# A change to a kernel

A Trainium2 kernel in raw Bass. Each change is traced through the code before it is run; then its result is given, and at the end why.

## The inputs

From the reference program:

~~~python
D_MODEL = 1024
BATCH = 1
SEQ = 1024
DEPTH = 1
CHUNK = 64
Q_BLOCK = 128
SB_HEAD_DIM = 64
SB_HEADS = (D_MODEL // 2) // SB_HEAD_DIM
SB_WIDTH = SB_HEADS * SB_HEAD_DIM
GLA_HEADS = 4
GLA_DV = (D_MODEL // 2) // GLA_HEADS
GLA_DK = GLA_DV // 2
GLA_VWIDTH = GLA_HEADS * GLA_DV
GLA_KWIDTH = GLA_HEADS * GLA_DK
GLA_GATE_RANK = 16
GLA_TAU = 16.0
MIX_WIDTH = SB_WIDTH + GLA_VWIDTH
D_FF = 2816
CONV_WIDTH = 3
N_MOD = 6
EPS = 1e-6
IN_SPLITS = (SB_WIDTH, SB_WIDTH, SB_WIDTH,
             GLA_KWIDTH, GLA_KWIDTH, GLA_VWIDTH,
             GLA_VWIDTH, GLA_GATE_RANK)
IN_WIDTH = sum(IN_SPLITS)
HEAD_DIM = 64
SWA_HEADS = 8
SWA_KV_HEADS = 2
SWA_WINDOW = 128
DSA_HEADS = 8
DSA_KV_RANK = 128
IDX_HEADS = 8
IDX_DIM = 64
IDX_TOPK_MAX = 256
DSA_QBLOCK = 128
REL_BUCKETS = 32
REL_MAX_DIST = 128
N_SELF_HEADS = SWA_HEADS + DSA_HEADS
MEM_LEN = 256
MEM_HEADS = 4
MEM_HEAD_DIM = D_MODEL // MEM_HEADS
D_FF_2 = 4 * D_MODEL
DN_ALPHA = (2.0 * DEPTH) ** 0.25
LN_EPS = 1e-5
def setup_inputs(seed=0):
    out = dict(first_inputs(seed))
    for name, value in second_inputs(seed + 1).items():
        if name != "x":
            out[name + "_2"] = value
    return out
def setup_inputs(seed=0):
    import zlib
    import numpy as np
    out = dict(_drawn_inputs(seed))
    spreads = {}
    factors = {'g_gla_out': 6.221,
     'g_norm2': 3.825,
     'b_conv': 7.446,
     'ln_emb_b_2': 4.741,
     'b_in_2': 8.0,
     'swa_sinks_2': 59.432,
     'dsa_kv_norm_g_2': 8.0,
     'idx_k_ln_g_2': 8.0,
     'idx_k_ln_b_2': 8.0,
     'b_o_2': 6.518,
     'ln1_b_2': 5.226,
     'xa_bq_2': 64.0,
     'xa_bkv_2': 8.0,
     'xa_bo_2': 6.676,
     'ln2_b_2': 5.478,
     'b_up_2': 8.0,
     'b_down_2': 8.0,
     'ln3_b_2': 5.589}
    for name, (base, spread) in spreads.items():
        noise = np.random.default_rng([zlib.crc32(name.encode()), seed]).standard_normal(out[name].shape)
        drawn = base * np.exp(spread * noise) if base else spread * noise
        out[name] = __import__('jax').numpy.asarray(drawn.astype(out[name].dtype))
    for name, factor in factors.items():
        out[name] = (out[name] * factor).astype(out[name].dtype)
    return out
~~~

## The kernel

This version passes the check below. Parts that the changes do not touch are left out, as marked.

~~~python
from contextlib import ExitStack
import numpy as np
import concourse.bass as bass
from concourse import mybir
from concourse.alu_op_type import AluOpType as ALU
F = mybir.dt.float32
R = mybir.dt.float32r
U32 = mybir.dt.uint32
I32 = mybir.dt.int32
BF = mybir.dt.bfloat16
ACT = mybir.ActivationFunctionType
AX = mybir.AxisListType.X
ds = bass.ds
P = 128
S = 1024
D = 1024
NT = S // P
KT = D // P
CW = 256
NEG = -1e30
# ... lines 21 to 23 left out
SB_HEADS, HD = 8, 64
# ... lines 25 to 32 left out
TOPK = 256
# ... lines 34 to 37 left out
    def __init__(self, nc, ctx, dram):
        self.nc, self.ctx, self.dram = nc, ctx, dram
        self.named, self.used_sems = {}, []
        self.psum = ctx.enter_context(nc.psum_tensor("psum", [P, 8 * 512], F))
        self.bank = [self.psum[:, 512 * b:512 * b + 512] for b in range(8)]
        self.x = self.sb(ctx, "residual", [P, NT, D])
        self.ident = self.sb(ctx, "ident", [P, P])
        self.stats = self.sb(ctx, "x_stats", [P, NT, 12])
        self.w_raw = [self.sb(ctx, f"w_raw{s}", [P, KT * CW]) for s in range(2)]
        self.w_hl_at = nc.sbuf_base
        self.w_hl = [self.sb(ctx, f"w_hl{s}", [P, 2, KT * CW], R) for s in range(2)]
        self.w_hi, self.w_lo = ([w[:, part, :] for w in self.w_hl] for part in range(2))
        names = ("w_loaded", "w_hi_done", "w_ready", "lin_mm", "lin_evac", "lin_stored")
        self.wsem = {n: [self.sem(f"{n}{s}") for s in range(2)] for n in names}
        self.wbase = {n: [0, 0] for n in names}
        self.next_slot = 0
        self.used_sems = []
    def sb(self, ctx, name, shape, dt=F):
        self.named[name] = self.named.get(name, 0) + 1
        if self.named[name] > 1:
            name = f"{name}_{self.named[name]}"
        return ctx.enter_context(self.nc.sbuf_tensor(name, shape, dt))
    def over(self, name, shape, dt, offset):
        self.named[name] = self.named.get(name, 0) + 1
        return self.nc.alloc_sbuf_tensor_at(f"{name}_{self.named[name]}", shape, dt, offset=offset)
    def w_hl_offset(self, s, part, n):
        return self.w_hl_at + 4 * ((2 * s + part) * KT * CW + n)
    def sem(self, name):
        handle = self.nc.alloc_semaphore(name=name)
        self.used_sems.append(handle)
        return handle
# ... lines 69 to 80 left out
        return self.nc.dram_tensor(name, shape, F, kind="Internal").ap()
# ... lines 82 to 94 left out
    made, rel_in, rel_mm, rel_out = (k.sem(x) for x in ("ident_made", "rel_in", "rel_mm", "rel_out"))
# ... lines 96 to 130 left out
    def __init__(self, k, c, keep):
        d = self.d = k.dram
        self.k, self.n = k, 6 * KT
        self.acc = k.sb(keep, "ada_acc", [P, self.n])
        self.turned_rows = k.sb(keep, "ada_rows", [4 * KT, P])
        self.crow = k.sb(c, "ada_c", [P, D])
        self.ring = [k.sb(c, f"ada_w{s}", [P, D]) for s in range(self.RING)]
        self.bias = k.sb(c, "ada_b", [P, self.n])
        self.gains = k.sb(c, "ada_g", [P, 2 * KT])
        self.c_in, self.small_in, self.c_ready, self.one_added = (
            k.sem("ada_" + x) for x in ("c_in", "small_in", "c_ready", "one_added"))
        self.loaded = [k.sem(f"ada_loaded{s}") for s in range(self.RING)]
        self.prod, self.summed = k.sem("ada_prod"), k.sem("ada_summed")
# ... lines 144 to 147 left out
    def load(self, e, n):
        reached(e, self.summed, n - self.RING + 1)
        e.dma_start(self.ring[n % self.RING][:, :], self.d["w_ada"][n, :, :]).then_inc(self.loaded[n % self.RING], 16)
# ... lines 151 to 166 left out
        sem = lambda x: k.sem(f"n1_{x}")
# ... lines 168 to 173 left out
        mv = k.sb(c, "n1_mv", [P, NT, 2])
# ... lines 175 to 177 left out
        sc = k.sb(c, "n1_scale", [P, KT])
# ... lines 179 to 278 left out
    def __init__(self, k, w, n, kind, hh=None, hl=None, width=CW, tokens=S, banks=None, first_slot=None, halves_first=False):
        self.k, self.w, self.n, self.kind, self.hh, self.hl = k, w, n, kind, hh, hl
        self.width, self.tokens = width, tokens
        self.banks = (2 * tokens // S if tokens == S else 0) * 2 if kind == "T" else tokens // (2 * P)
        if tokens < S:
            self.banks = 1
        self.banks = banks or self.banks
        self.base = {name: list(v) for name, v in k.wbase.items()}
        self.early_done = {"load": 0, "hi": 0, "lo": 0}
        self.s0 = self.first_slot = k.next_slot if first_slot is None else first_slot
        k.next_slot = self.s0 ^ n % 2
        self.halves_first, self.begun = halves_first, {}
        self.uses = [0, 0]
        for s in range(2):
            uses = self.uses[s] = (n + 1 - (s ^ self.s0)) // 2
            for name, step in (("w_loaded", 16), ("w_hi_done", 1), ("w_ready", 1), ("lin_mm", self.banks),
                               ("lin_evac", self.banks)):
                k.wbase[name][s] += step * uses
# ... lines 297 to 311 left out
    def load(self, sp, c, i, s):
        if not self.own("load", c):
            return
        sp.wait_ge(*self.at("w_ready", s, i))
        sp.dma_start(self.k.w_raw[s][:, 0:KT * self.width], self.w[c, :, :]).then_inc(self.k.wsem["w_loaded"][s], 16)
# ... lines 317 to 379 left out
    def early_products(self, pe, hh, hl, b, ch=0):
# ... lines 381 to 398 left out
def project(k, name, lin, dst, bias=None, ahead=None, mods=None, turns=None, mod_rows=None, mod_stored=None):
# ... lines 400 to 574 left out
def residual_norm(k, name, src, lin, kind, gain, shift, hh, hl, ahead, gate=None, gate_row=None, bias=None, before=None, aside=None,
                  aside_done=None, y_at=None):
# ... lines 577 to 580 left out
        sem = lambda x: k.sem(f"{name}_{x}")
# ... lines 582 to 591 left out
        mv = k.sb(c, f"{name}_mv", [P, NT, 2])
# ... lines 593 to 820 left out
    def __init__(self, k, uses, w_up, w_down):
        self.k, self.uses, self.first = k, uses, (w_up[0, :, :], w_up[1, :, :])
        self.first_slot, self.begun = 0, 0
        self.up_mm = k.nc.alloc_semaphore(name=f"up_mm_{uses[0]}_{uses[1]}")
        self.early_done = {"load": 0, "hi": 0, "lo": 0}
        self.base = {name: list(v) for name, v in k.wbase.items()}
        for s in range(2):
            k.wbase["w_loaded"][s] += 16 * uses[s]
            k.wbase["w_hi_done"][s] += uses[s]
            k.wbase["w_ready"][s] += uses[s]
# ... lines 831 to 845 left out
    def load(self, sp, s, use, src):
        if self.own("load", s, use):
            sp.wait_ge(*self.at("w_ready", s, use))
            sp.dma_start(self.k.w_raw[s][:, :], src).then_inc(self.k.wsem["w_loaded"][s], 16)
# ... lines 850 to 861 left out
def up_products(k, pe, hh, hl, mm, slot=0, banks=range(4)):
    w_hi, w_lo = k.w_hi[slot], k.w_lo[slot]
    for b in banks:
        f, half = b % 2, b // 2
# ... lines 866 to 875 left out
    tile, half = out // 2, out % 2
# ... lines 877 to 888 left out
        sem = lambda n: k.sem("ffn1_" + n)
# ... lines 890 to 902 left out
        mv = k.sb(c, "ffn1_mv", [P, NT, 2])
# ... lines 904 to 917 left out
        conv_in, padded, up_out, conved, silued, prod, mult, a_hi_done, a_lo_done, dn_mm, dn_out, w_gated = (
            sem(n) for n in ("conv_in", "padded", "up_out", "conved", "silued", "prod", "mult",
                             "a_hi", "a_lo", "dn_mm", "dn_out", "w_gated"))
# ... lines 921 to 1262 left out
        sem = lambda n: k.sem("ffn2_" + n)
# ... lines 1264 to 1274 left out
        mv = k.sb(c, "ffn2_mv", [P, NT, 2])
# ... lines 1276 to 1460 left out
def reached(e, sem, value):
    if not isinstance(value, int) or value > 0:
        e.wait_ge(sem, value)
# ... lines 1464 to 1466 left out
        sem = lambda n: k.sem("sb_" + n)
        q = k.sb(c, "sb_q", [P, S])
        q_split = [k.sb(c, f"sb_q_split{s}", [P, S], R) for s in range(2)]
        kk, k_lo = [], []
# ... lines 1471 to 1474 left out
        k_hi = [k.sb(c, f"sb_k_hi{s}", [P, S], R) for s in range(2)]
# ... lines 1476 to 1486 left out
        made = sem("limit_made")
# ... lines 1488 to 1494 left out
        LATE = 4
# ... lines 1496 to 1499 left out
                def load(h):
                    s = h % 2
                    reached(sp, out, NT * (h - 1))
                    for r in range(2):
                        sp.dma_start(kk[s][r * HD:(r + 1) * HD, :],
                                     qkT[(SB_HEADS + h) * HD:(SB_HEADS + h + 1) * HD, :]).then_inc(loaded[s], 16)
                    reached(sp, los, 2 * h - 1)
                    for r in range(2):
                        sp.dma_start(q[r * HD:(r + 1) * HD, :], qkT[h * HD:(h + 1) * HD, :]).then_inc(loaded[s], 16)
# ... lines 1509 to 1686 left out
def gla(k, gqT, pn, gf, w_fg, b_fg, g_out, mix, ahead=None):
# ... lines 1688 to 1690 left out
    with ExitStack() as c:
        sem = lambda n: k.sem("gla_" + n)
        qT = k.sb(c, "gla_qT", [P, 2, S])
# ... lines 1694 to 1726 left out
        with nc.Block() as block:
# ... lines 1728 to 1813 left out
            def _(act):
# ... lines 1815 to 1828 left out
                act.activation(decay[:, :, :], TOT[:, 0:2 * NC].rearrange("p (a b) -> p a b", a=2), ACT.Exp,
                               scale=1.0 / GATE_TAU).then_inc(decay_done, 1)
# ... lines 1831 to 1902 left out
    return hot
# ... lines 1904 to 1931 stand in the diff
        (v_in, sink_in, made, k_rounded, k_split, q_rounded, q_split_done, z_done, logit, maxed, shifted, sunk, p_done,
         e_done, turned, pT_done, pv, den, rden, out) = (
            sem(n) for n in ("v_in", "sink_in", "made", "k_rounded", "k_split", "q_rounded", "q_split", "z", "logit",
# ... lines 1935 to 1937 left out
        vs = lambda u: k.bank[6 + u % 2][:, 0:QT * (HD + 1)].rearrange("p (i d) -> p i d", d=HD + 1)
        tiles = lambda u: range(QT * (u % 2), QT * (u % 2) + QT)
        with nc.Block() as block:
            @block.sync
# ... lines 1942 to 1964 stand in the diff
                    sp.wait_ge(out, 2 * (h + 1))
                    sp.dma_start(mix[:, h * HD:(h + 1) * HD].rearrange("(i p) d -> p i d", p=P),
# ... lines 1967 to 1969 left out
            @block.gpsimd
# ... lines 1971 to 1992 stand in the diff
            def _(pe):
# ... lines 1994 to 2001 stand in the diff
                        lo = 0 if i else P
                        for part in (k_hi, k_lo):
                            mm = pe.matmul(zs(u)[:, j, lo:2 * P], q_split[h % 2][:, i * P:(i + 1) * P],
# ... lines 2005 to 2007 left out
                def turn_p(u):
                    pe.wait_ge(p_done, QT * (u + 1))
# ... lines 2010 to 2024 left out
                    mm.then_inc(pv, 1)
# ... lines 2026 to 2037 stand in the diff
                    act.wait_ge(shifted, u + 1)
                    for j, i in enumerate(tiles(u)):
# ... lines 2040 to 2042 left out
                    act.wait_ge(sunk, u + 1)
# ... lines 2044 to 2049 stand in the diff
                    lo = 0 if u % 2 else 1
# ... lines 2051 to 2071 stand in the diff
                        lo = P if u % 2 == 0 and a == 0 else 0
                        dve.scalar_tensor_tensor(
# ... lines 2074 to 2081 stand in the diff
                    dve.wait_ge(shifted, u + 1)
                    dve.tensor_scalar(cols("sinkd", u), cols("shift", u), sink[:, h:h + 1], None, ALU.add)\
# ... lines 2084 to 2098 left out
def index_scores(k, cbT, ik_dram, iw_dram, cn, cT, iqT, ik_hi, ik_lo, iw, score, ahead=None):
    nc, d = k.nc, k.dram
    with ExitStack() as c:
        sem = lambda n: k.sem("idx_" + n)
# ... lines 2103 to 2114 left out
        mv = k.sb(c, "idx_mv", [P, NT, 2])
        q = [k.sb(c, f"idx_q{s}", [P, S]) for s in range(2)]
        q_split = [k.w_hi[s][:, 0:S] for s in range(2)]
# ... lines 2118 to 2124 left out
        q_hi, q_lo, z_done, r_done, added, masked = (sem(n) for n in ("q_hi", "q_lo", "z", "relu", "added", "masked"))
# ... lines 2126 to 2128 left out
        with nc.Block() as block:
# ... lines 2130 to 2142 left out
            def _(pe):
# ... lines 2144 to 2155 left out
                def scores(n):
                    h, i = n // NT, n % NT
                    L = (i + 1) * P
# ... lines 2159 to 2173 left out
            def _(act):
# ... lines 2175 to 2188 left out
                def round_q(n):
                    h = n // NT
                    if n % NT == 0:
                        act.wait_ge(loaded[h % 2], 32 * (h // 2 + 1))
                        reached(act, z_done, NT * (h - 1))
                        act.activation(q_split[h % 2][:, :], q[h % 2][:, :], ACT.Copy).then_inc(q_hi, 1)
                def relu(n):
                    L = (n % NT + 1) * P
# ... lines 2197 to 2208 left out
            def _(pool):
# ... lines 2210 to 2215 left out
                for i in range(NT):
                    blk = score[:, i, i * P:(i + 1) * P]
                    pool.wait_ge(added, N - NT + i + 1)
                    pool.affine_select(out=blk, in_=blk, compare_op=ALU.is_ge, fill=NEG, base=0,
                                       pattern=[[-1, P]], channel_multiplier=1).then_inc(masked, 1)
                pool.wait_ge(masked, NT)
            @block.vector
            def _(dve):
# ... lines 2224 to 2227 left out
                for i in range(NT):
                    dve.bn_aggr(mv[:, i, :], st[:, i, :]).then_inc(aggr, 1)
# ... lines 2230 to 2232 left out
                for i in range(NT):
                    dve.tensor_scalar(ik[:, i, :], ik[:, i, :], mv[:, i, 0:1], rstd[:, i:i + 1],
                                      ALU.subtract, ALU.mult).then_inc(ik_steps, 1)
# ... lines 2236 to 2256 left out
                def add(n):
                    h, i = n // NT, n % NT
                    L = (i + 1) * P
# ... lines 2260 to 2263 left out
                    else:
                        dve.wait_ge(added, n - NT + 1)
                        dve.scalar_tensor_tensor(out=score[:, i, 0:L], in0=r[n % 2][:, 0:L],
# ... lines 2267 to 2284 stand in the diff
        over = k.sb(c, "top_over", [P, na])
        sign = k.sb(c, "top_sign", [P, na])
        need = k.sb(c, "top_need", [P, n])
        minus = k.sb(c, "top_minus", [P, 1])
        hit = [k.sb(c, f"top_hit{j}", [P, S], BF) for j in range(2)]
# ... lines 2290 to 2296 stand in the diff
        step, counted, thr_set, signed, chosen, masked = (
# ... lines 2298 to 2303 stand in the diff
        mh, ml = (flat(h)[:, 0:M].rearrange("p (a m) -> p a m", a=KT) for h in (hh, hl))
# ... lines 2305 to 2310 left out
        first_v = 2 * lin_q.n + lin_k.n
        after = [(5 * (m + 1)) // 2 + 2 if m < 2 * lin_q.n else 26 + (3 * (m - 2 * lin_q.n)) // 2
                 for m in range(len(pieces))]
        with nc.Block() as block:
            @block.sync
            def _(sp):
                sp.dma_start(bq[:, :], jobs[0][2]).then_inc(bias_in, 16)
                sp.dma_start(bk[:, :], jobs[1][2]).then_inc(bias_in, 16)
                sp.dma_start(v_row[:, :], rows(b_v)).then_inc(bias_in, 16)
                def load(m):
                    if m < len(steps):
                        lin, ch, i, sl = steps[m]
                        lin.load(sp, ch, i, sl)
                load(0)
                load(1)
                for m, piece in enumerate(pieces):
# ... lines 2327 to 2329 left out
                    if piece[:4] == steps[lin_q.n] and f == 0:
# ... lines 2331 to 2336 stand in the diff
                        sp.wait_ge(*lin.at("lin_evac", sl, 4 * i + 2 * f + 2 if lin is lin_q else i + 1))
                    dst, src = jobs[(lin_q, lin_k, lin_v).index(lin)][1], stage[m % 2]
# ... lines 2339 to 2344 left out
                    else:
                        sp.dma_start(dst[:, ch * CW:(ch + 1) * CW].rearrange("(i p) n -> p i n", p=P),
# ... lines 2347 to 2352 stand in the diff
                pe.wait_ge(mem_lo, 2)
# ... lines 2354 to 2358 left out
            def _(act):
# ... lines 2360 to 2363 left out
                def count(b):
                    act.wait_ge(thr_set, b + 1)
                    for j, i in enumerate(on_act):
                        L = (i + 1) * P
                        t = nd + j
                        act.activation(signs[j][:, 0:L], score[:, i, 0:L], ACT.Sign, bias=thr_f()[:, t:t + 1],
                                       accum_out=cnt[:, t:t + 1]).then_inc(signed, 1)
# ... lines 2371 to 2377 left out
                for m, piece in enumerate(pieces):
# ... lines 2379 to 2387 left out
                    else:
                        act.wait_ge(*lin.at("lin_mm", sl, i + 1))
                        for g in range(2):
                            cols = slice(g * CW, (g + 1) * CW)
                            a = act.activation(stage[m % 2][:, cols], lin.out(sl, 0)[:, cols], ACT.Identity,
                                               bias=bk[:, 2 * ch + g:2 * ch + g + 1] if lin is lin_k else 0.0)
# ... lines 2394 to 2399 stand in the diff
                        bits_done = count_to(after[m] + 3)
                        for j in range(2):
# ... lines 2402 to 2413 stand in the diff
                    m = first_v + v
# ... lines 2415 to 2427 left out
                for j in range(2):
                    half = slice(j * KT // 2, (j + 1) * KT // 2)
                    pool.wait_ge(mem_hi, j + 1)
                    pool.tensor_tensor(ml[:, half, :], raw_half(j), mh[:, half, :].bitcast(F),
                                       ALU.subtract).then_inc(mem_lo, 1)
                for m in range(lin_q.n + 1, len(steps)):
                    lo(m)
# ... lines 2435 to 2440 stand in the diff
            @block.vector
            def _(dve):
                dve.memset(thr[:, :], 0).then_inc(thr_set, 1)
                dve.memset(minus[:, :], NEG).then_inc(step, 1)
                for t, i in enumerate(tiles):
                    goal_t = TOPK if t < nd else 2 * TOPK - (i + 1) * P
                    dve.memset(goal[:, t:t + 1], float(goal_t)).then_inc(step, 1)
# ... lines 2448 to 2454 left out
                def count(b):
                    for t, i in enumerate(on_dve):
                        L = (i + 1) * P
                        reached(dve, counted, b * nd + t - 1)
                        dve.tensor_scalar(hit[t % 2][:, 0:L], score[:, i, 0:L], thr_f()[:, t:t + 1], None, ALU.is_ge,
                                          ALU.add, accum_out=cnt[:, t:t + 1]).then_inc(counted, 1)
# ... lines 2461 to 2475 left out
                th = lambda t: kept[:, :].bitcast(F)[:, t:t + 1]
                for j, i in enumerate(on_act):
                    L, t = (i + 1) * P, nd + j
                    sc = score[:, i, 0:L]
                    chained(dve.tensor_scalar(gt[:, 0:L], sc, th(t), None, ALU.is_gt, ALU.add,
                                              accum_out=cnt[:, t:t + 1]))
# ... lines 2482 to 2485 left out
                    chained(dve.scalar_tensor_tensor(out=rank[:, 0:L], in0=sc, scalar=sign[:, j:j + 1],
                                                     in1=rank[:, 0:L], op0=ALU.mult, op1=ALU.add))
                    chained(dve.tensor_reduce(over[:, j:j + 1], rank[:, 0:L], AX, ALU.min))
# ... lines 2489 to 2512 stand in the diff
        sem = lambda n: k.sem("dsa_" + n)
# ... lines 2514 to 2516 left out
        q_split = [k.sb(c, f"dsa_q_split{s}", [P, S], R) for s in range(2)]
        at = nc.sbuf_base
        kk = [k.sb(c, f"dsa_k{s}", [P, S]) for s in range(2)]
        k_lo = [k.over(f"dsa_k_lo{s}", [P, S], R, at + 4 * S * s) for s in range(2)]
        k_hi = [k.sb(c, f"dsa_k_hi{s}", [P, S], R) for s in range(2)]
# ... lines 2522 to 2524 left out
        band = [k.sb(c, f"dsa_band{s}", [P, 2 * P]) for s in range(2)]
# ... lines 2526 to 2531 left out
        q_in = [sem(f"q_in{s}") for s in range(2)]
        band_in = [sem(f"band_in{s}") for s in range(2)]
        stored = [sem(f"stored{s}") for s in range(2)]
        (far_in, uk_in, uv_in, made, v_mm, v_done, k_mm, k_out, k_rounded, k_split, q_rounded, q_split_done, z_done,
         band_done, logit, biased, shifted, p_done, turned, pT_done, pv, rden, out) = (
            sem(n) for n in ("far_in", "uk_in", "uv_in", "made", "v_mm", "v", "k_mm", "k_out", "k_rounded", "k_split",
# ... lines 2538 to 2543 left out
        with nc.Block() as block:
            @block.sync
            def _(sp):
                for r in range(2):
                    sp.dma_start(uk[:, :, r, :], w_uk.rearrange("h c d -> c h d")).then_inc(uk_in, 16)
                def load(h):
                    s = h % 2
                    reached(sp, q_split_done, h - 1)
                    for r in range(2):
                        sp.dma_start(q[s][r * HD:(r + 1) * HD, :], qbT[h * HD:(h + 1) * HD, :]).then_inc(q_in[s], 16)
                    reached(sp, biased, NT * (h - 1))
                    sp.dma_start(band[s][:, :], bands(h)).then_inc(band_in[s], 16)
# ... lines 2556 to 2584 left out
            def _(pe):
# ... lines 2586 to 2595 left out
                def scores(n):
                    h, i = n // NT, n % NT
                    L = (i + 1) * P
# ... lines 2599 to 2637 left out
            def _(act):
# ... lines 2639 to 2649 left out
                def weights(n):
                    L = (n % NT + 1) * P
# ... lines 2652 to 2672 left out
            def _(dve):
# ... lines 2674 to 2678 left out
                def logits(n):
                    h, i = n // NT, n % NT
                    L = (i + 1) * P
# ... lines 2682 to 2711 left out
def query_memory(k, lin, hh, hl, kT_dram, v_dram, bias, after):
    nc = k.nc
    KF, H = MEM_HD // P, MEM_HEADS
    N, STEPS = H * NT, H * NT // 2
    with ExitStack() as c:
        sem = lambda n: k.sem("xa_" + n)
        q = [k.sb(c, f"xa_q{s}", [P, KF, S]) for s in range(2)]
        kT = [k.sb(c, f"xa_kT{s}", [P, KF, MEM]) for s in range(2)]
# ... lines 2720 to 2931 left out
def build(nc, d, out):
    with ExitStack() as ctx:
# ... lines 2934 to 2937 left out
        p2T = k.scratch("p2T", [1792, S])
        p2N = k.scratch("p2N", [S, 200])
        mkT = k.scratch("mkT", [D, MEM])
        mv = k.scratch("mv", [MEM, D])
        mix = k.scratch("mix", [S, D])
        bands = k.scratch("bands", [SWA_HEADS + DSA_HEADS, P, BAND])
# ... lines 2944 to 2973 left out
        with ExitStack() as c:
            low_at = nc.sbuf_base
            k.sb(c, "low", [P, NT * DC + S + NT * S])
            gate1 = k.over("gate1", [P, D], F, low_at + 32 * S + 64)
# ... lines 2978 to 2983 stand in the diff
                              gate=gate1, gate_row=mod2[0, :], ahead=ffn, aside=store_bands,
# ... lines 2985 to 2989 left out
                lin_mk, lin_mv = memory_linears(k, d["xa_wkv"])
# ... lines 2991 to 2995 left out
                with ExitStack() as c3:
                    ik_hi = k.sb(c3, "index_k_hi", [P, S], R)
                    ik_lo = k.sb(c3, "index_k_lo", [P, S], R)
                    iw = k.sb(c3, "index_w", [P, NT, DSA_HEADS])
# ... lines 3000 to 3009 stand in the diff
                             lambda h: band_of(bands, SWA_HEADS + h), d["rel_last"], mix[:, 512:1024], ahead=lin_o)
# ... lines 3011 to 3032 left out
def laid_out(i):
    i = {name: np.asarray(a) for name, a in i.items()}
    w = i["w_in"][0]
    q, kk, v, gq, gk, gv, gg, gf = np.split(w, np.cumsum([512, 512, 512, 256, 256, 512, 512]), axis=1)
    w2 = i["w_in_2"][0]
    cuts = np.cumsum([512, 128, 128, 512, 128, 512, 64])
    qa, ka, va, qb, cb, iq, ik, iw = np.split(w2, cuts, axis=1)
# ... lines 3040 to 3069 left out
def kernel(**inputs):
# ... lines 3071 to 3074 left out
    dram = {name: nc.dram_tensor(f"in_{name}", a.shape, F, kind="ExternalInput").ap() for name, a in arrays.items()}
# ... lines 3076 to 3079 left out
~~~

## The check

Each version is built for the chip and then run in the instruction-level simulator with its race detector on. The run must end, and the outputs must be finite and agree with the reference within bounds. A version can fail by a data race, a semaphore race, a deadlock, NaN or inf, wrong values, a read of memory that it has not written, or a refusal by the build. The simulator fills memory that was never written with NaN and refuses most reads of bytes that still belong to an earlier tile.

## Change 1, to the kernel above

~~~diff
--- before.py
+++ after.py
@@ -1904,28 +1904,36 @@
 def band_of(scratch, g):
     flat = scratch[g, :, :].rearrange("p y -> (p y)")
     return flat[P - 1:P - 1 + P * (BAND - 1)].rearrange("(p y) -> p y", y=BAND - 1)[:, 0:2 * P]
-def window_attention(k, qT, kT, va, bands, sinks, mix):
+def window_attention(k, qT, kT, va, bands, sinks, mix, head, score, kept):
     nc = k.nc
     with ExitStack() as c:
         sem = lambda n: k.sem("swa_" + n)
         H, QT = SWA_HEADS, NT // 2
         U = 2 * H
-        q = [k.sb(c, f"swa_q{s}", [P, S]) for s in range(2)]
-        q_split = [k.sb(c, f"swa_q_split{s}", [P, S], R) for s in range(2)]
-        kk, k_lo = [], []
-        for g in range(2):
-            at = nc.sbuf_base
-            kk.append(k.sb(c, f"swa_k{g}", [P, S]))
-            k_lo.append(k.over(f"swa_k_lo{g}", [P, S], R, at))
-        k_hi = [k.sb(c, f"swa_k_hi{g}", [P, S], R) for g in range(2)]
+        p = [k.sb(c, f"swa_p{s}", [P, QT, 2 * P]) for s in range(2)]
+        at = nc.sbuf_base
+        k.sb(c, "swa_first", [P, 4 * S])
+        k1_at = nc.sbuf_base
+        kk = [head.kk, k.sb(c, "swa_k1", [P, S])]
+        k_lo = [head.k_lo, k.over("swa_k_lo1", [P, S], R, k1_at)]
+        k_hi = [head.k_hi, k.sb(c, "swa_k_hi1", [P, S], R)]
+        q = [head.q, k.sb(c, "swa_q1", [P, S])]
+        q_split = [head.q_split, k.sb(c, "swa_q_split1", [P, S], R)]
+        band = [head.band, k.sb(c, "swa_band", [P, 4 * P])[:, 2 * P:4 * P]]
+        gt, same = (k.sb(c, f"swa_hit{j}", [P, S], BF) for j in range(2))
+        rank = k.sb(c, "swa_rank", [P, S])
+        cnt = k.sb(c, "swa_cnt", [P, len(SELECTED)])
+        need = k.sb(c, "swa_need", [P, len(SELECTED)])
+        minus = k.sb(c, "swa_minus", [P, 1])
         vv = k.sb(c, "swa_v", [P, NT, 2, HD + 1])
-        band = [k.sb(c, f"swa_band{s}", [P, 2 * P]) for s in range(2)]
         sink = k.sb(c, "swa_sink", [P, H])
-        p = [k.sb(c, f"swa_p{s}", [P, QT, 2 * P]) for s in range(2)]
         pT_ = [k.sb(c, f"swa_pT{s}", [P, QT, 2, P]) for s in range(2)]
         st = {n: k.sb(c, "swa_" + n, [P, U * QT]) for n in ("max", "shift", "sinkd", "esink", "den", "rden")}
         o = [k.sb(c, f"swa_o{s}", [P, NT, HD]) for s in range(2)]
-        k_in = [sem(f"k_in{g}") for g in range(2)]
+        above, needed, equal, ranked, allowed, chosen, masked = (
+            sem(n) for n in ("above", "needed", "equal", "ranked", "allowed", "chosen", "masked"))
+        LATE = len(SELECTED) - EARLY_TIES
+        k_in = sem("k_in")
         q_in = [sem(f"q_in{s}") for s in range(2)]
         band_in = [sem(f"band_in{s}") for s in range(2)]
         stored = [sem(f"stored{s}") for s in range(2)]
@@ -1942,23 +1950,19 @@
             def _(sp):
                 def load(h):
                     s = h % 2
-                    reached(sp, q_split_done, h - 1)
+                    reached(sp, q_split_done, h - 2)
                     for r in range(2):
                         sp.dma_start(q[s][r * HD:(r + 1) * HD, :], qT[h * HD:(h + 1) * HD, :]).then_inc(q_in[s], 16)
                     reached(sp, logit, 5 * (h - 1))
                     sp.dma_start(band[s][:, :], bands(h)).then_inc(band_in[s], 16)
-                def load_k(g):
-                    for r in range(2):
-                        sp.dma_start(kk[g][r * HD:(r + 1) * HD, :], kT[g * HD:(g + 1) * HD, :]).then_inc(k_in[g], 16)
-                load_k(0)
-                load(0)
                 sp.dma_start(sink[:, :], rows(sinks)).then_inc(sink_in, 16)
+                load(1)
                 sp.wait_ge(made, 1)
                 for g in range(2):
                     sp.dma_start(vv[:, :, g, 0:HD], va[:, g * HD:(g + 1) * HD].rearrange("(i p) n -> p i n", p=P))\
                       .then_inc(v_in, 16)
-                load(1)
-                load_k(1)
+                for r in range(2):
+                    sp.dma_start(kk[1][r * HD:(r + 1) * HD, :], kT[HD:2 * HD, :]).then_inc(k_in, 16)
                 for h in range(H):
                     if h + 2 < H:
                         load(h + 2)
@@ -1971,22 +1975,18 @@
             def _(pool):
                 pool.memset(vv[:, :, :, :], 1.0).then_inc(made, 1)
                 pool.memset(p[0][:, 0, 0:P], NEG).then_inc(made, 1)
-                def split_k(g):
-                    pool.wait_ge(k_rounded, g + 1)
-                    pool.tensor_tensor(k_lo[g][:, :], kk[g][:, :], k_hi[g][:, :].bitcast(F), ALU.subtract)\
-                        .then_inc(k_split, 1)
+                pool.memset(minus[:, :], NEG).then_inc(made, 1)
                 def split_q(h):
                     s = h % 2
-                    pool.wait_ge(q_rounded, h + 1)
+                    pool.wait_ge(q_rounded, h)
                     pool.tensor_tensor(q_split[s][HD:P, :], q[s][HD:P, :], q_split[s][HD:P, :].bitcast(F),
                                        ALU.subtract).then_inc(q_split_done, 1)
-                split_k(0)
+                split_q(1)
+                pool.wait_ge(q_split_done, 1)
+                pool.wait_ge(k_rounded, 1)
+                pool.tensor_tensor(k_lo[1][:, :], kk[1][:, :], k_hi[1][:, :].bitcast(F), ALU.subtract)\
+                    .then_inc(k_split, 1)
                 pool.wait_ge(k_split, 1)
-                split_q(0)
-                split_q(1)
-                pool.wait_ge(q_split_done, 2)
-                split_k(1)
-                pool.wait_ge(k_split, 2)
                 for h in range(2, H):
                     split_q(h)
             @block.tensor
@@ -1994,8 +1994,8 @@
                 def scores(u):
                     h, g = u // 2, u // 2 // SWA_GROUP
                     if u % 2 == 0:
-                        pe.wait_ge(q_split_done, h + 1)
-                        pe.wait_ge(k_split, g + 1)
+                        reached(pe, q_split_done, h)
+                        reached(pe, k_split, g)
                     if u >= 2:
                         pe.wait_ge(logit, 5 * ((u - 2) // 2) + (3 if u % 2 == 0 else 5))
                     for j, i in enumerate(tiles(u)):
@@ -2026,12 +2026,9 @@
                 unrolled(U, [(0, scores), (1, turn_p), (2, values)])
             @block.scalar
             def _(act):
-                def round_k(g):
-                    act.wait_ge(k_in[g], 32)
-                    act.activation(k_hi[g][:, :], kk[g][:, :], ACT.Copy).then_inc(k_rounded, 1)
                 def round_q(h):
                     s = h % 2
-                    act.wait_ge(q_in[s], 32 * (h // 2 + 1))
+                    act.wait_ge(q_in[s], 32 * ((h + 1) // 2))
                     reached(act, z_done, 2 * (h - 1))
                     act.activation(q_split[s][:, :], q[s][:, :], ACT.Copy).then_inc(q_rounded, 1)
                 def weights(u):
@@ -2044,6 +2041,13 @@
                     act.activation(cols("esink", u), cols("sinkd", u), ACT.Exp).then_inc(e_done, 1)
                     if u % 2 == 0 and 2 <= u // 2 + 1 < H:
                         round_q(u // 2 + 1)
+                    if u % 4 == 2 and 1 <= u // 4 <= LATE:
+                        mask(u // 4 - 1)
+                def mask(j):
+                    i = SELECTED[EARLY_TIES + j]
+                    act.wait_ge(chosen, j + 1)
+                    act.activation(score[:, i, 0:(i + 1) * P], rank[:, 0:(i + 1) * P], ACT.Identity, scale=-NEG,
+                                   bias=minus[:, 0:1]).then_inc(masked, 1)
                 def copy_turned(u):
                     act.wait_ge(turned, u + 1)
                     reached(act, pv, u - 1)
@@ -2051,21 +2055,53 @@
                     act.activation(pT_[u % 2][:, :, :, :].rearrange("p i b y -> p (i b) y")[:, lo:2 * QT, :],
                                    k.psum[:, 2048 + lo * P:3072].rearrange("p (a y) -> p a y", y=P), ACT.Copy)\
                        .then_inc(pT_done, 1)
-                round_k(0)
-                round_q(0)
+                act.wait_ge(made, 3)
                 round_q(1)
-                round_k(1)
+                act.wait_ge(k_in, 32)
+                act.activation(k_hi[1][:, :], kk[1][:, :], ACT.Copy).then_inc(k_rounded, 1)
                 unrolled(U, [(1, copy_turned), (0, weights)])
+                act.wait_ge(masked, LATE)
             @block.vector
             def _(dve):
                 dve.wait_ge(sink_in, 16)
                 dve.wait_ge(made, 2)
+                def tie(u):
+                    j, phase = divmod(u - 1, 4)
+                    if not 0 <= j < LATE:
+                        return
+                    t, L = EARLY_TIES + j, (SELECTED[EARLY_TIES + j] + 1) * P
+                    sc, th = score[:, SELECTED[t], 0:L], kept[:, :].bitcast(F)[:, t:t + 1]
+                    if phase == 0:
+                        reached(dve, chosen, j)
+                        dve.tensor_scalar(gt[:, 0:L], sc, th, None, ALU.is_gt, ALU.add, accum_out=cnt[:, t:t + 1])\
+                           .then_inc(above, 1)
+                    elif phase == 1:
+                        dve.wait_ge(above, j + 1)
+                        dve.tensor_scalar(need[:, t:t + 1], cnt[:, t:t + 1], -1.0, float(TOPK), ALU.mult, ALU.add)\
+                           .then_inc(needed, 1)
+                        dve.tensor_scalar(same[:, 0:L], sc, th, None, ALU.is_equal).then_inc(equal, 1)
+                    elif phase == 2:
+                        dve.wait_ge(equal, j + 1)
+                        reached(dve, masked, j)
+                        dve.tensor_tensor_scan(rank[:, 0:L], same[:, 0:L], same[:, 0:L], 0.0, ALU.add, ALU.max)\
+                           .then_inc(ranked, 1)
+                    else:
+                        dve.wait_ge(ranked, j + 1)
+                        dve.wait_ge(needed, j + 1)
+                        dve.scalar_tensor_tensor(out=same[:, 0:L], in0=rank[:, 0:L], scalar=need[:, t:t + 1],
+                                                 in1=same[:, 0:L], op0=ALU.is_le, op1=ALU.mult).then_inc(allowed, 1)
+                def pick(u):
+                    j, phase = divmod(u - 1, 4)
+                    if phase == 3 and 0 <= j < LATE:
+                        L = (SELECTED[EARLY_TIES + j] + 1) * P
+                        dve.wait_ge(allowed, j + 1)
+                        dve.tensor_tensor(rank[:, 0:L], gt[:, 0:L], same[:, 0:L], ALU.add).then_inc(chosen, 1)
                 def logits(u):
                     h, w, z = u // 2, p[u % 2], zs(u)
                     b = band[h % 2]
                     dve.wait_ge(z_done, u + 1)
-                    if u % 2 == 0:
-                        dve.wait_ge(band_in[h % 2], 16 * (h // 2 + 1))
+                    if u % 2 == 0 and h:
+                        dve.wait_ge(band_in[h % 2], 16 * ((h + 1) // 2))
                     reached(dve, turned, u - 1)
                     pairs = ((0, 2), (2, 4)) if u % 2 else ((0, 1), (1, 2), (2, 4))
                     for a, e in pairs:
@@ -2074,8 +2110,10 @@
                             out=w[:, a:e, lo:2 * P], in0=z[:, a:e, lo:2 * P], scalar=HD ** -0.5,
                             in1=b[:, lo:2 * P].rearrange("p (a y) -> p a y", a=1).broadcast_to([P, e - a, 2 * P - lo]),
                             op0=ALU.mult, op1=ALU.add).then_inc(logit, 1)
+                    tie(u)
                     dve.wait_ge(logit, 5 * (u // 2) + (5 if u % 2 else 3))
                     dve.tensor_reduce(cols("max", u), w[:, :, :], AX, ALU.max).then_inc(maxed, 1)
+                    pick(u)
                     dve.wait_ge(maxed, u + 1)
                     dve.tensor_scalar(cols("shift", u), cols("max", u), sink[:, h:h + 1], -1.0, ALU.max, ALU.mult)\
                        .then_inc(shifted, 1)
@@ -2267,18 +2305,29 @@
                                                  scalar=iw[:, i, h:h + 1], in1=score[:, i, 0:L],
                                                  op0=ALU.mult, op1=ALU.add).then_inc(added, 1)
                 unrolled(N, [(0, add)])
-def select_top(k, score, jobs, mem, b_v, hh, hl):
+ON_DVE, ON_ACT = (2, 3, 4, 6), (5, 7)
+SELECTED = ON_DVE + ON_ACT
+EARLY_TIES = 3
+ALONE = TOPK // P
+class FirstHead:
+    def __init__(self, k, at, qT, kT, band):
+        self.k, self.qT, self.kT, self.band_of = k, qT, kT, band
+        names = ("k0", "k_hi0", "q0", "q_split0")
+        self.kk, self.k_hi, self.q, self.q_split = (
+            k.over("first_" + n, [P, S], R if n in ("k_hi0", "q_split0") else F, at + 4 * S * (j + 2))
+            for j, n in enumerate(names))
+        self.k_lo = k.over("first_k_lo0", [P, S], R, at + 8 * S)
+        self.band = k.over("first_band0", [P, 2 * P], F, at + 40 * S)
+def select_top(k, score, jobs, mem, b_v, hh, hl, kept, head, pick_at):
     nc = k.nc
-    T0 = TOPK // P
-    on_dve, on_act = (2, 3, 4, 6), (5, 7)
-    tiles = on_dve + on_act
+    T0 = ALONE
+    on_dve, on_act, tiles = ON_DVE, ON_ACT, SELECTED
     n, nd, na = len(tiles), len(on_dve), len(on_act)
     lin_q, lin_k, lin_v = (job[0] for job in jobs)
     flat = lambda h: h[:, :, :].rearrange("p a t -> p (a t)")
     with ExitStack() as c:
         sem = lambda x: k.sem("top_" + x)
         thr = k.sb(c, "top_thr", [P, n], U32)
-        kept = k.sb(c, "top_kept", [P, n], U32)
         cnt = k.sb(c, "top_cnt", [P, n])
         goal = k.sb(c, "top_goal", [P, n])
         enough = k.sb(c, "top_enough", [P, n], U32)
@@ -2290,7 +2339,9 @@
         gt, same = hit
         rank = k.sb(c, "top_rank", [P, S])
         signs = [rank[:, :].bitcast(BF)[:, j * S:(j + 1) * S] for j in range(2)]
-        picked = lambda m, i: rank[:, 512 * m:512 * m + (i + 1) * P] if m < T0 else rank[:, 0:(i + 1) * P]
+        ahead = tuple(range(T0)) + tiles[0:EARLY_TIES]
+        picks = [k.over(f"top_pick{m}", [P, (i + 1) * P], F, pick_at + 4 * P * sum(j + 1 for j in ahead[0:m]))
+                 for m, i in enumerate(ahead)]
         stage = [k.sb(c, f"top_stage{j}", [P, S]) for j in range(2)]
         bq = k.sb(c, "top_bias_q", [P, 2 * lin_q.n])
         bk = k.sb(c, "top_bias_k", [P, 2 * lin_k.n])
@@ -2298,6 +2349,7 @@
             sem(x) for x in ("step", "counted", "thr_set", "signed", "chosen", "masked"))
         bias_in, mem_in, mem_hi, mem_lo, staged = (
             sem(x) for x in ("bias_in", "mem_in", "mem_hi", "mem_lo", "staged"))
+        head_in, head_hi, head_lo = (sem(x) for x in ("head_in", "head_hi", "head_lo"))
         stored = [sem(f"stored{j}") for j in range(2)]
         thr_f = lambda: thr[:, :].bitcast(F)
         M = KT * MEM
@@ -2331,6 +2383,11 @@
                         for j in range(2):
                             sp.wait_ge(stored[j], 16 * lin_q.n)
                             sp.dma_start(stage[j][:, :], mem[:, j * S:(j + 1) * S]).then_inc(mem_in, 16)
+                        for r in range(2):
+                            half = slice(r * HD, (r + 1) * HD)
+                            sp.dma_start(head.kk[half, :], head.kT).then_inc(head_in, 16)
+                            sp.dma_start(head.q[half, :], head.qT).then_inc(head_in, 16)
+                        sp.dma_start(head.band[:, :], head.band_of).then_inc(head_in, 16)
                     if lin is lin_v:
                         sp.wait_ge(staged, ch + 1)
                     else:
@@ -2347,6 +2404,7 @@
                                      src[:, 0:2 * CW].rearrange("p (i n) -> p i n", i=2)).then_inc(stored[m % 2], 16)
                 for j in range(2):
                     sp.wait_ge(stored[j], 16 * ((len(pieces) + 1 - j) // 2))
+                sp.wait_ge(head_in, 80)
             @block.tensor
             def _(pe):
                 lin_q.products(pe)
@@ -2394,6 +2452,10 @@
                         a.then_inc(k.wsem["lin_evac"][sl], 1)
                     if lin is not lin_q or f == 1:
                         hi(steps.index(piece[:4]) + 2)
+                    if m == first_v:
+                        act.wait_ge(head_in, 80)
+                        act.activation(head.k_hi[:, :], head.kk[:, :], ACT.Copy).then_inc(head_hi, 1)
+                        act.activation(head.q_split[:, :], head.q[:, :], ACT.Copy).then_inc(head_hi, 1)
                     if piece[:4] == steps[lin_q.n - 1] and f == 1:
                         for j in range(2):
                             act.wait_ge(*lin_q.at("lin_mm", j, lin_q.banks * lin_q.uses[j]))
@@ -2402,12 +2464,11 @@
                             act.wait_ge(mem_in, 32)
                             act.activation(mh[:, j * KT // 2:(j + 1) * KT // 2, :], raw_half(j), ACT.Copy)\
                                .then_inc(mem_hi, 1)
-                for t, i in enumerate(tuple(range(T0)) + tiles):
-                    act.wait_ge(chosen, t + 1)
-                    L = (i + 1) * P
-                    act.activation(score[:, i, 0:L], picked(t, i), ACT.Identity, scale=-NEG,
+                for m, i in enumerate(ahead):
+                    act.wait_ge(chosen, m + 1)
+                    act.activation(score[:, i, 0:(i + 1) * P], picks[m][:, :], ACT.Identity, scale=-NEG,
                                    bias=minus[:, 0:1]).then_inc(masked, 1)
-                act.wait_ge(masked, NT)
+                act.wait_ge(masked, len(ahead))
             @block.gpsimd
             def _(pool):
                 def add_bias(v):
@@ -2435,6 +2496,14 @@
                     v = m - 2 - lin_q.n - lin_k.n
                     if v >= 0:
                         add_bias(v)
+                pool.wait_ge(head_hi, 1)
+                pool.tensor_tensor(head.k_lo[:, :], head.kk[:, :], head.k_hi[:, :].bitcast(F), ALU.subtract)\
+                    .then_inc(head_lo, 1)
+                pool.wait_ge(head_hi, 2)
+                pool.wait_ge(head_lo, 1)
+                pool.tensor_tensor(head.q_split[HD:P, :], head.q[HD:P, :], head.q_split[HD:P, :].bitcast(F),
+                                   ALU.subtract).then_inc(head_lo, 1)
+                pool.wait_ge(head_lo, 2)
                 for v in range(max(0, lin_v.n - 2), lin_v.n):
                     add_bias(v)
                 pool.wait_ge(staged, lin_v.n)
@@ -2489,24 +2558,23 @@
                     chained(dve.tensor_tensor(th(t), over[:, j:j + 1], sign[:, j:j + 1], ALU.mult))
                 def choose(m, e):
                     e.then_inc(chosen, 1)
+                dve.wait_ge(mem_hi, 2)
                 for i in range(T0):
-                    L = (i + 1) * P
-                    choose(i, dve.tensor_scalar(picked(i, i), score[:, i, 0:L], NEG, None, ALU.is_gt))
-                for t, i in enumerate(tiles):
+                    choose(i, dve.tensor_scalar(picks[i][:, :], score[:, i, 0:(i + 1) * P], NEG, None, ALU.is_gt))
+                for t, i in enumerate(tiles[0:EARLY_TIES]):
                     L = (i + 1) * P
                     sc = score[:, i, 0:L]
-                    dve.wait_ge(chosen, T0 + t)
                     chained(dve.tensor_scalar(gt[:, 0:L], sc, th(t), None, ALU.is_gt, ALU.add,
                                               accum_out=cnt[:, t:t + 1]))
                     chained(dve.tensor_scalar(need[:, t:t + 1], cnt[:, t:t + 1], -1.0, float(TOPK), ALU.mult,
                                               ALU.add))
                     chained(dve.tensor_scalar(same[:, 0:L], sc, th(t), None, ALU.is_equal))
-                    dve.wait_ge(masked, t + T0)
                     chained(dve.tensor_tensor_scan(rank[:, 0:L], same[:, 0:L], same[:, 0:L], 0.0, ALU.add, ALU.max))
                     chained(dve.scalar_tensor_tensor(out=same[:, 0:L], in0=rank[:, 0:L], scalar=need[:, t:t + 1],
                                                      in1=same[:, 0:L], op0=ALU.is_le, op1=ALU.mult))
-                    choose(t, dve.tensor_tensor(picked(T0 + t, i), gt[:, 0:L], same[:, 0:L], ALU.add))
-                dve.wait_ge(chosen, NT)
+                    choose(t, dve.tensor_tensor(picks[T0 + t][:, :], gt[:, 0:L], same[:, 0:L], ALU.add))
+                    dve.wait_ge(chosen, T0 + t + 1)
+                dve.wait_ge(chosen, len(ahead))
 def sparse_attention(k, qbT, w_uk, w_uv, cT, mask, bands, rel_last, mix, ahead=None):
     nc = k.nc
     with ExitStack() as c:
@@ -2978,6 +3046,9 @@
             cn = k.over("latents", [P, NT, DC], F, low_at)
             cT = k.over("latentsT", [DC, S], F, low_at + 4 * NT * DC)
             score = k.over("index_score", [P, NT, S], F, low_at + 4 * NT * DC + 4 * S)
+            kept = k.sb(c, "top_kept", [P, 16], U32)[:, 0:len(SELECTED)]
+            head_at = nc.sbuf_base
+            head = FirstHead(k, head_at, p2T[768:768 + HD, :], p2T[640:640 + HD, :], band_of(bands, 0))
             with ExitStack() as c2:
                 lin_out.hh, lin_out.hl = hh, hl = halves(c2)
                 residual_norm(k, "out1", mix, lin_out, "rms", mod2[2, :], mod2[1, :], hh, hl,
@@ -3000,10 +3071,11 @@
                     index_scores(k, p2T[512:640, :], p2N[:, 128:192], p2N[:, 192:200], cn, cT, p2T[0:512, :],
                                  ik_hi, ik_lo, iw, score, ahead=lin_T2)
                 select_top(k, score, ((lin_T2, p2T[768:1792, :], d["b_in2_T2"]), (lin_mk, mkT, d["xa_bk"]),
-                                      (lin_mv, mv, None)), d["memT"], d["xa_bv"], hh, hl)
+                                      (lin_mv, mv, None)), d["memT"], d["xa_bv"], hh, hl,
+                           kept, head, head_at + 24 * S)
             k.free_sems()
             window_attention(k, p2T[768:1280, :], p2T[640:768, :], p2N[:, 0:128], lambda h: band_of(bands, h),
-                             d["sinks"], mix[:, 0:512])
+                             d["sinks"], mix[:, 0:512], head, score, kept)
             lin_o = Linear(k, d["w_o"], D // CW, "N", first_slot=0)
             lin_q = Linear(k, d["xa_wq"], D // CW, "T", first_slot=0, halves_first=True)
             sparse_attention(k, p2T[1280:1792, :], d["w_uk"], d["w_uv"], cT, score,
~~~

### Trace

1. Hunks in order.
 - `window_attention` setup: arguments `head, score, kept`; slot 0 of q, q_split, k, k_hi, k_lo and band becomes `head.*`; placeholder `swa_first`; new gt, same, rank, cnt, need, minus; seven new semaphores; `k_in` single.
 - SP: head 0 and group 0 loads go, the `q_split_done` threshold shifts by one head.
 - Pool: `minus` memset, splits of head 0 and group 0 go.
 - PE: `reached` on `q_split_done` and `k_split`.
 - Act: `mask(j)`, `made` 3, round of head 0 gone.
 - DVE: `tie`, `pick`, band wait changed.
 - Module: `SELECTED`, `FirstHead`; `select_top` gets `picks` and head preparation on SP, Act, Pool; DVE ties cut to three tiles.
 - `build`: `kept`, `head_at`, calls.

2. Addresses, as offsets from `head_at` in units of 1024 bytes. `FirstHead`: k0 and k_lo0 8-12, k_hi0 12-16, q0 16-20, q_split0 20-24, band 40-41. In `window_attention`, which runs after `c2` closes, so from the same base: p is 2 x 4 = 0-8, `swa_first` 8-24, k1 24-28, k_hi1 28-32, q1 32-36, q_split1 36-40, `swa_band` 40-42 with its second half 41-42. Every head buffer is covered by a placeholder of the same range, and nothing else lands there. The 0-8 region written by Pool's memset of p does not reach k0.

3. Do the same bytes hurt `select_top`? `halves(c2)` is the first allocation in `c2`; its body is left out, but `hh`, `hl` hold KT x S 4-byte elements, 32 each: 0-32 and 32-64 if allocated in that order. `mh` and `ml` use `[:, 0:M]`, M = 8 x 256 elements = 8: 0-8 and 32-40. Head takes 8-24 and 40-41. `picks` start at 24; lengths (1+2+3+4+5) x 512 bytes = 7.5, so 24-31.5. All disjoint.

4. Is the old content of `hh`, `hl` still being read by `lin_q` when the head DMAs write? They sit under `if piece[:4] == steps[lin_q.n] and f == 0`, after `sp.wait_ge(stored[j], 16 * lin_q.n)` for both j. `lin_q` has 1024/256 = 4 chunks and two pieces each, 8 stores over two stages, 4 x 16 per stage: all stored, hence all products evacuated. The same wait covers the source `p2T[768:832]`, which those stores write. `p2T[640:704]` is outside this job's 768:1792, and bands were stored during `out1`. The DMA guidance in the Trainium skill asks for the full completion count before a dependent DMA; these waits give it.

5. `picks` on DVE: `dve.wait_ge(mem_hi, 2)`. Act raises `mem_hi` only after `act.wait_ge(*lin_q.at("lin_mm", j, ...))` for both slots, so PE has finished with `hh`. Could Act in turn be waiting for DVE's choice? Its counts at that point follow `thr_set`, from the search before this line; its masks come after the piece loop. No cycle.

6. Head preparation. Five DMAs give `head_in` 80, and Act waits for exactly 80 at m = `first_v` = 2 x 4 + `lin_k.n`, later than SP's issue point. `head_hi` 1 orders Act's read of kk before Pool overwrites it as k_lo; `head_hi` 2 precedes the q subtraction; `head_lo` 2 ends Pool. Does Pool's position hold up Act? The last `lo(m)` in Pool's loop needs an Act `hi` made after `first_v`; Act reaches it without the head result of Pool. The remaining `add_bias` calls follow, and `head_hi` is already coming from Act earlier in its own queue. It closes.

7. Early ties on DVE. `masked` waits vanish: Act now reads `picks[m]`, one buffer per tile, not `rank`. So `rank` has no Act reader in that phase. Gt and same are reused after `dve.wait_ge(chosen, T0 + t + 1)`. Chosen ends at 5, masked at 5. Score tile i is overwritten only after its chosen increment, behind all reads. The helper `chained` is left out; its calls keep their old sequence.

8. Window counts. `split_q(1)` takes `q_split_done` to 1, `split_q(h)` to h. PE waits h: none for head 0, whose data is from the previous block. `load(2)` has threshold 0 on `q_split_done`: it overwrites head.q, already consumed in `select_top`, while PE reads q_split. Its band write waits logit 5, head 0's five updates. `q_in`: h=1 expects 32, h=2 expects 32 x (3//2) = 32, h=3 expects 64, h=7 expects 128. `band_in`: h=1 16, h=2 16, h=7 64. `k_in` 32 has two DMAs; `k_split` 1 serves g=1. `round_q(2)` waits `z_done` 2, so PE has left slot 0.

9. Semaphore `made` at 3: Pool issues three memsets. Act waits 3 before any `minus` read, DVE 2 covers the p memset, and SP 1 covers vv. No waiter remains on the removed `k_in[g]`.

10. `tie` by hand. u=0: divmod(-1, 4) = (-1, 3), returns. u=1: gt and cnt for tile 6 (t=3). u=2: `above` 1, need, same. u=3: `equal` 1, rank scan. u=4: `ranked` 1, `needed` 1, same in place; then `pick` waits `allowed` 1, writes rank, chosen 1. u=5: `chosen` 1 guards gt. u=6 rewrites same, whose last reader was pick. u=7: `masked` 1 guards rank. u=9..12 run t=5, tile 7. Each producer-reader pair on DVE has a semaphore, as the Vector page demands for same-engine reads after writes.

11. Can DVE at u=7 deadlock on `masked` 1? Act does `mask(0)` in `weights(6)`: u%4 = 2, u//4 = 1. That needs shifted 7 and sunk 7, both from `logits(6)`, earlier on DVE. Before it, `round_q(4)` needs the q copies of `load(4)`, which SP issues after `out` reaches 4 and `q_split_done` 2; its band copy also waits logit 15 (heads 0-2, through u=5). `out` 4 is from u=0..3; DVE's stage lag is left out. PE does values(3) at its trip 5, so a lag of 2 or 3 finishes u=3 by DVE trip 6. `copy_turned(5)` needs turned 6 and pv 4, both available after `weights(5)`. Then `mask(0)` needs chosen 1, done at u=4. At u=11 the same offsets hold for mask(1). Mask(2) falls at u=14 <16, and the final `act.wait_ge(masked, LATE)` sees 3.

12. Values. Tiles 2, 3, 4 are handled early with t=0..2; SELECTED[3:6] = 6, 5, 7 with t=3..5, matching the column order of `kept`. `kept` is allocated in `c`, so it outlives `top_*`. Only masked tiles are read by `sparse_attention`, and the Act end wait covers them.

13. Legality and room. The new Act read of rank and write of score are fp32 in SBUF; DVE ops are those `select_top` uses, on operands of all 128 partitions. Growth in `window_attention` is 8 KiB plus small items, against roughly 185 KiB in use, below about 208. `minus` is a [P, 1] bias. Nothing is refused on the printed rules.

14. Weighing. No fault was met. The riskiest access is the head buffers inside `hh`, closed by `sp.wait_ge(stored[j], 16 * lin_q.n)` and the matching placeholder ranges. The residual risk is the hidden lag of DVE's output stage and the hidden order in `halves`. The forecast is a pass.

Verdict before the run: it passes the check (chance of passing: 84 in 100).

### Result

The version passed the check. It also gave the right result on a Trainium2 chip.

## Why change 1 passed

A near version failed with a data race:

~~~text
RaceCondition: Serialization hazard (Pool instruction with Q7 core 4 reading SBUF partitions 64-79 then Pool instruction with Q7 core 0 reading SBUF partitions 64-79): the earlier instruction is Pool instruction #199 and engine Pool is only synchronized with Pool instructions through #195 when the current instruction issues; two Q7 cores both reading, or both writing, the same 16 SBUF partitions at the same time can corrupt data and hang the Pool engine (seen on trn2 hardware). Make the Pool engine wait for the earlier instruction's completion before it issues the current one.
Earlier instruction:
[cut]
~~~

From that version to this one:

~~~diff
--- before.py
+++ after.py
@@ -2501,10 +2501,11 @@
                     .then_inc(head_lo, 1)
                 pool.wait_ge(head_hi, 2)
+                pool.wait_ge(head_lo, 1)
                 pool.tensor_tensor(head.q_split[HD:P, :], head.q[HD:P, :], head.q_split[HD:P, :].bitcast(F),
                                    ALU.subtract).then_inc(head_lo, 1)
+                pool.wait_ge(head_lo, 2)
                 for v in range(max(0, lin_v.n - 2), lin_v.n):
                     add_bias(v)
                 pool.wait_ge(staged, lin_v.n)
-                pool.wait_ge(head_lo, 2)
             @block.vector
             def _(dve):
~~~

The change could most easily have broken in Pool's new head preparation inside `select_top`. The first subtraction, into `head.k_lo`, covers all 128 partitions. The second works on `[HD:P]`, partitions 64 to 127. The Q7 cores are counted from the operand's start partition, so partitions 64-79 belong to core 4 in the first and to core 0 in the second.

What holds them apart is `pool.wait_ge(head_lo, 1)` between the two, since the first ends in `.then_inc(head_lo, 1)`. `pool.wait_ge(head_lo, 2)` directly after the second does the same before `add_bias(v)`.

The near version lacked the first wait and had the second only at the end of the Pool stream. Its message names core 4, then core 0, both reading partitions 64-79, with Pool synchronized only through #195 when the later instruction issues and #199 the earlier one. That fits the `head.k_lo` subtraction followed by the `head.q_split` one, likely that pair, since the message's instruction text is cut. `pool.wait_ge(head_hi, 2)` does not help: it waits on Act, not on Pool's own subtraction.

In `window_attention` the same switch is guarded by `pool.wait_ge(q_split_done, 1)` and `pool.wait_ge(k_split, 1)`.

The trace in hindsight. The forecast was right, but the trace never tested the Pool core hazard. Step 6 says "`head_lo` 2 ends Pool", which is loose: as the step itself adds, `add_bias` calls follow, and then `pool.wait_ge(staged, lin_v.n)`. It does not mention `pool.wait_ge(head_lo, 1)`. Step 8 counts `split_q(1)` without asking why waits on Pool's own semaphores stand around it. Step 14 names the head buffers as the riskiest access, but for the bytes they share with `hh`; the near version broke in Pool's work on those buffers, over its cores. Step 13's "Growth in `window_attention` is 8 KiB plus small items" holds: gt and same take 2 KiB each, rank 4 KiB, `swa_band` grows the band total not at all (2 KiB before and after), and `swa_first` adds 16 KiB while slot 0 of k, k_hi, q and q_split leaves 16. Steps 3, 11 and 13 leaned on left-out lines; the pass settles those doubts for the simulator.

To carry over. When consecutive Pool compute instructions start at different partitions and both read, or both write, some of the same ones, as a full-height subtraction followed by one on `[HD:P]`, check that the Pool engine is made to wait for the earlier one's completion before it issues the later one, by a wait that covers it, directly or through another engine, or by an explicit drain, even if both only read the shared partitions.
